# A change to a kernel

A Trainium2 kernel in raw Bass. Each change is traced through the code before it is run; then its result is given, and at the end why.

## The inputs

From the reference program:

~~~python
D_MODEL = 1024
BATCH = 1
SEQ = 512
DEPTH = 2
N_GROUPS = 4
GROUP_WIDTH = D_MODEL // N_GROUPS
D_MIX = N_GROUPS * GROUP_WIDTH
HEAD_DIM = 64
N_HEADS_G = GROUP_WIDTH // HEAD_DIM
RWKV_LORA = 32
RWKV_DECAY_SCALE = math.exp(-0.5)
RWKV_LNX_EPS = 64e-5
RWKV_IN = 3 * GROUP_WIDTH + 2 * RWKV_LORA
RWKV_COLS = RWKV_IN + GROUP_WIDTH
BRANCH_COLS = 4 * GROUP_WIDTH
W_IN_COLS = RWKV_COLS + 3 * BRANCH_COLS
CONV_WIDTH = 3
MOBA_BLOCK = 256
MOBA_TOPK = 3
MOBA_QBLOCK = 128
RET_CHUNK = 128
REL_BUCKETS = 32
REL_MAX_DIST = 128
NORM_EPS = 1e-6
kernel_name = "hymba_style_rwkv7_conv_moba_retnet_hybrid"
_drawn_inputs = setup_inputs
def setup_inputs(seed: int = 0) -> dict:
    key = jax.random.key(seed)
    ks = jax.random.split(key, 17)
    f32 = jnp.float32
    nrm = lambda k, shape: jax.random.normal(k, shape, f32)
    G, L = GROUP_WIDTH, RWKV_LORA
    return {
        "x": nrm(ks[0], (BATCH, SEQ, D_MODEL)),
        "norm_w": 1.0 + 0.02 * nrm(ks[1], (DEPTH, D_MODEL)),
        "w_in": nrm(ks[2], (DEPTH, D_MODEL, W_IN_COLS)) * D_MODEL ** -0.5,
        "w_out": nrm(ks[3], (DEPTH, D_MIX, D_MODEL)) * D_MIX ** -0.5,
        "rwkv_mu": jax.random.uniform(ks[4], (DEPTH, RWKV_IN), f32),
        "rwkv_w0": 0.5 * nrm(ks[5], (DEPTH, G)),
        "rwkv_w2": nrm(ks[6], (DEPTH, L, G)) * 0.5 * L ** -0.5,
        "rwkv_a0": 0.5 * nrm(ks[7], (DEPTH, G)),
        "rwkv_a2": nrm(ks[8], (DEPTH, L, G)) * 0.5 * L ** -0.5,
        "rwkv_k_k": 0.85 + 0.05 * nrm(ks[9], (DEPTH, G)),
        "rwkv_k_a": 1.0 + 0.05 * nrm(ks[10], (DEPTH, G)),
        "rwkv_r_k": 0.1 * nrm(ks[11], (DEPTH, N_HEADS_G, HEAD_DIM)),
        "rwkv_lnx_w": 1.0 + 0.02 * nrm(ks[12], (DEPTH, G)),
        "rwkv_lnx_b": 0.02 * nrm(ks[13], (DEPTH, G)),
        "conv_w": nrm(ks[14], (DEPTH, CONV_WIDTH, G)) * CONV_WIDTH ** -0.5,
        "rel_bias": 0.5 * nrm(ks[15], (REL_BUCKETS, N_HEADS_G)),
        "final_norm_w": 1.0 + 0.02 * nrm(ks[16], (D_MODEL,)),
    }
def setup_inputs(seed=0):
    import zlib
    import numpy as np
    out = dict(_drawn_inputs(seed))
    spreads = {}
    factors = {'rwkv_k_k': 8.0,
     'rwkv_lnx_w': 6.953,
     'rwkv_lnx_b': 6.882,
     'final_norm_w': 8.165,
     'rel_bias': 3.522}
    for name, (base, spread) in spreads.items():
        noise = np.random.default_rng([zlib.crc32(name.encode()), seed]).standard_normal(out[name].shape)
        drawn = base * np.exp(spread * noise) if base else spread * noise
        out[name] = __import__('jax').numpy.asarray(drawn.astype(out[name].dtype))
    for name, factor in factors.items():
        out[name] = (out[name] * factor).astype(out[name].dtype)
    return out
~~~

## The kernel

This version passes the check below. Parts that the changes do not touch are left out, as marked.

~~~python
import math
from contextlib import ExitStack
import numpy as np
import concourse.bass as bass
from concourse import mybir
F32 = mybir.dt.float32
F32R = mybir.dt.float32r
I32 = mybir.dt.int32
U8 = mybir.dt.uint8
ALU = mybir.AluOpType
ACT = mybir.ActivationFunctionType
AX_X = mybir.AxisListType.X
P = 128
DEPTH = 2
T = 512
# ... lines 16 to 18 left out
N = 64
NT = T // P
KT = D // P
CH = 64
NCH = T // CH
MATS = NT * HEADS
# ... lines 25 to 32 left out
RAW, HI, LO = 2, 4, 4
# ... lines 34 to 72 left out
def chunk_place(c):
    return c ^ 1 if c // 2 % 2 else c
def slot(t, h):
    return (t % 2 * (NT // 2) + t // 2) * HEADS + h
IMAGE = [(j, odd, c) for j in range(2 * HEADS) for odd in range(2) for c in range(2)]
def unit_blocks(u):
    out, at = [], 0
    for qb in PARTS[u % len(PARTS)]:
        out.append((qb, at, (qb + 1) * P))
        at += (qb + 1) * P
    return out
def unit_first(u):
    return sum(2 * len(PARTS[v % len(PARTS)]) for v in range(u))
def layer_steps():
    s = [("k_pair",)]
# ... lines 88 to 96 stand in the diff
    last = [("gate", "ret", 0), ("gate", "ret", 1)] + [("copy", j) for j in ("mq0", "mk0", "mq1", "mk1")] + [("gate", "moba", 0), ("gate", "moba", 1)]
    last += [("conv_c", 0), ("conv_c", 1), ("conv_h", 0), ("conv_h", 1), ("conv_b", 0), ("conv_b", 1), ("gate", "conv", 0), ("gate", "conv", 1)]
    slots = 2 * len(last)
    mid, after = [[] for _ in range(slots)], [[] for _ in range(slots)]
# ... lines 101 to 109 stand in the diff
        mid[i].append(step)
    for c in range(1, NCH - 1):
        mid[12 + c].insert(0, ("chain", c))
    after[9] += [("ret_root",), ("ret_recip", 0)]
    for u in range(UNITS + 1):
        if u > 0:
            mid[11 + 2 * u].append(("attend_turn", u - 1))
            after[11 + 2 * u].append(("attend_values", u - 1))
            if u % 3 == 0:
                after[11 + 2 * u].append(("attend_out", u // 3 - 1))
        if u < UNITS:
            after[11 + 2 * u].append(("attend_scores", u))
            mid[12 + 2 * u].append(("attend_norm", u))
    for i, step in [(10, ("ret_recip", 1)), (11, ("ret_recip", 2)), (12, ("ret_recip", 3)), (13, ("ret_finish", 0)), (14, ("ret_finish", 1)),
# ... lines 124 to 126 left out
    for i in range(slots):
        step, job = last[i // 2], project_name(last[i // 2])
# ... lines 129 to 134 left out
INV0 = 4
# ... lines 136 to 145 left out
def bank_jobs():
    turns = [(f"h{t}{a}", 4 + (2 * t + a) % 4, 1) for t in range(NT) for a in range(2)]
    pro = [("nw0", 2, 0), ("nw1", 3, 0)] + turns + [("params0", 4, 1), ("params1", 5, 1)]
    layer = []
    projections = []
    def proj(name, readers, bank=None):
# ... lines 152 to 156 left out
    def any6(name, readers=1, banks=(2, 3, 4, 5, 6, 7)):
        layer.append((name, banks[turn[0] % len(banks)], readers))
        turn[0] += 1
    for step in STEPS:
# ... lines 161 to 163 left out
        elif kind == "quarter":
            proj(step[1], 2 if "_g" in step[1] else 1)
        elif kind == "shift":
            proj(step[1], 2)
        elif kind == "copy":
            proj(step[1], 1)
        elif kind == "gate":
            proj(f"{step[1]}_g{step[2]}", 2)
        elif kind == "kk_square":
            any6("kk0"), any6("kk1")
        elif kind == "lora":
            for n in ("zw0", "za0", "zw1", "za1"):
                any6(n)
        elif kind == "bonus":
# ... lines 178 to 188 stand in the diff
        elif kind == "inverse_x":
            layer += [(f"x{step[1]}_0", 5, 1), (f"x{step[1]}_1", 6, 1)]
# ... lines 191 to 197 stand in the diff
            layer += [(f"pt{step[1]}_{hh}", 2 + hh, 1) for hh in range(2)]
        elif kind == "attend_values":
# ... lines 200 to 206 stand in the diff
            layer += [("g0", 5, 1), ("g1", 6, 1), ("h0", 7, 1), ("h1", 4, 1)]
        elif kind == "chunk_q":
            layer += [("q0", 6, 1), ("q1", 5, 1)]
        elif kind == "chunk_y1":
            layer += [("y0", 5, 1), ("y1", 6, 2)]
        elif kind == "chain":
            layer.append((f"chain{step[1]}", 7, 1))
        elif kind == "retain_scores":
            layer += [(f"rs{2 * step[1] + hh}", 2 + hh, 1) for hh in range(2)]
        elif kind == "retain_values":
            layer.append((f"ret_y{step[1]}", 4, 1))
# ... lines 218 to 229 left out
def trunk_kernel(nc, x, norm_w, w_in, w_out, rwkv_mu, rwkv_w0, rwkv_w2, rwkv_a0, rwkv_a2, rwkv_k_k,
# ... lines 231 to 239 left out
        for name, bank, readers in names:
# ... lines 241 to 246 left out
        bank, nf, nr, readers = place[part, name]
# ... lines 248 to 251 left out
    with ExitStack() as ctx:
        def sb(name, shape, dt=F32):
            return ctx.enter_context(nc.sbuf_tensor(name, shape, dt))
        bank = [ctx.enter_context(nc.psum_tensor(f"bank{i}", [P, 512], F32)) for i in range(8)]
# ... lines 256 to 261 left out
        PG = 1040
# ... lines 263 to 282 left out
        def const(name):
            a, b = COL[name]
            return cst[:, a:b]
        ident, head_mean = const("ident"), const("head_mean")
        one, norm_eps, lnx_eps = (units[:, i:i + 1] for i in range(3))
        R, K, V, TH, TA, KN, PI = (pair(i) for i in (0, 1, 2, 3, 4, 5, 7))
        Pd = pages[:, 6 * PG:7 * PG].rearrange("p (a c t) -> p a c t", a=2, c=NCH)
        AR = pages[:, 8 * PG:8 * PG + 2048].rearrange("p (x a t) -> p x a t", x=2, a=2)
# ... lines 291 to 295 left out
        rows = {n: page(i).rearrange("p (t c) -> p t c", t=NT)
                for n, i in (("bet", 13), ("kap", 14), ("v", 15), ("mv", 2), ("rv", 23), ("rk", 20))}
        SC = pages[:, 16 * PG:16 * PG + MATS * 256].rearrange("p (m c) -> p m c", m=MATS)
# ... lines 299 to 301 left out
        RQ, RK = pair(21), pair(22)
# ... lines 303 to 319 left out
        RSB, PB, PT = pair(1), pair(1), pair(10)
# ... lines 321 to 324 left out
        RST = half(24, 1)[:, 0:2 * 3 * N].rearrange("p (a c i) -> p a c i", a=2, c=NT - 1)
# ... lines 326 to 343 left out
        def at(name, layer, n=None):
            return s(name), layer * SIGNALS[name] + (SIGNALS[name] if n is None else n)
        def full(job, layer):
            b, nf, _, _ = locate(job, layer)
            return bank_full[b], nf + 1
        def read(job, layer, n=None):
            b, _, nr, readers = locate(job, layer)
            return bank_read[b], nr + (readers if n is None else n)
        def ps(job, layer):
            return bank[locate(job, layer)[0]]
        def done(job, layer):
            return bank_read[locate(job, layer)[0]]
        def head_rows(hh):
            return slice(64 * hh, 64 * hh + 64)
# ... lines 358 to 383 left out
        def _(sp):
            def load(dst, src, name):
                sp.dma_start(dst, src).then_inc(s(name), 16)
# ... lines 387 to 389 left out
            def load_weights(i):
                layer, j = divmod(i, n_stream)
                if i >= 2 + RAW:
                    sp.wait_ge(s("w_split"), i - RAW + 1)
                n = 2 * LORA if STREAM[j] == "wa" else P
                if j < len(TILES):
                    c = TILE_COLS[TILES[j]]
                    dst, src = w_raw[:, i % RAW, :, 0:n], w_in[layer, :, c:c + n]
                else:
# ... lines 399 to 401 left out
                    src = w_out[layer, k * P:(k + 2) * P, a * T:(a + 1) * T]
                sp.dma_start(dst, src.rearrange("(k p) c -> p k c", p=P)).then_inc(s(f"w_loaded{i % RAW}"), 16)
# ... lines 404 to 416 left out
            sp.wait_ge(s("par_clear"), 1)
# ... lines 418 to 431 left out
                    load(lora_w[r * LORA:(r + 1) * LORA], w[:, :, p * P:(p + 1) * P].rearrange("l k c -> k l c"), "const_b")
            def blocks_of(scratch):
                return bass.AP(scratch.tensor, 0, [[BLK * CH + BLK, P], [CH, BLK], [1, BLK]])
            def chunk_rows(scratch, c, first, n):
                return bass.AP(scratch.tensor, (2 * first + c) * PITCH, [[CH, CH], [2 * PITCH, n], [1, CH]])
            def clear_inverses():
                sp.wait_ge(s("zeros"), 1)
# ... lines 439 to 445 stand in the diff
                load(A_blk, blocks_of(a_scratch), "blocks_in")
            def inverses_back(layer):
                sp.wait_ge(*at("blocks_done", layer))
                sp.wait_ge(s("cleared"), 32)
                load(blocks_of(t_scratch), T_blk, "t_out")
                sp.wait_ge(*at("blocks_turned", layer))
                load(blocks_of(tt_scratch), TT_blk, "tt_out")
                sp.wait_ge(s("t_out"), 16 * (layer + 1))
                for image in range(2):
                    for r in range(2):
                        load(Ti[head_rows(r), image], chunk_rows(t_scratch, r, 2 * HEADS * (image ^ r), 2 * HEADS), "t_back")
                sp.wait_ge(s("tt_out"), 16 * (layer + 1))
# ... lines 458 to 460 left out
            def bias_out():
                sp.wait_ge(s("bias_rows"), 1)
                load(bias_scratch.rearrange("h q c -> q h c")[:, :, 0:DIST], bias_rows, "bias_out")
            def skew_bias():
                sp.wait_ge(s("bias_out"), 16)
# ... lines 466 to 468 left out
            for layer in range(DEPTH):
                while i < (layer + 1) * n_stream:
                    j = i - layer * n_stream
                    if j == len(TILES) + 4:
                        sp.wait_ge(*full("moba_y1", layer))
                        weight = norm_w[layer + 1] if layer < DEPTH - 1 else final_norm_w
                        load(norm_next, weight.partition_broadcast(P), "next_loaded")
                        for n, t in enumerate(ROW_ORDER):
                            sp.wait_ge(*at("y_split", layer, 2 * n + 2))
                            if layer > 0:
                                sp.wait_ge(s("x_spill"), 16 * NT * layer)
# ... lines 480 to 488 left out
                    if j == TILES.index("mk0"):
                        sp.wait_ge(*full("za1", layer))
# ... lines 491 to 495 left out
                if layer < DEPTH - 1:
# ... lines 497 to 499 left out
                    for t in range(NT):
                        sp.wait_ge(*read(f"o1_{t}", layer))
                        load(x_scratch[t], x_rows[:, t, :], "x_spill")
            for t in range(NT):
                for a in range(2):
                    sp.wait_ge(*at(f"h_rows{a}", DEPTH, t + 1))
                    sp.dma_start(out[0, t * P:(t + 1) * P, a * T:(a + 1) * T], h_rows(t, a)).then_inc(s("stored"), 16)
            sp.wait_ge(s("stored"), 16 * 2 * NT)
        @block.gpsimd
        def _(pool):
            pool.memset(zeros[:, 0:P], 0.0).then_inc(s("zero_block"), 1)
            for to, value in ((one, 1.0), (norm_eps, NORM_EPS), (lnx_eps, LNX_EPS)):
                pool.memset(to, value).then_inc(s("units"), 1)
# ... lines 513 to 517 left out
            for i in range(DEPTH * n_stream):
# ... lines 519 to 521 left out
                for a in range(2):
# ... lines 523 to 528 left out
                    elif high_on_pool(i):
                        pool.wait_ge(*raw_in(i, a))
                        pool.tensor_tensor(w_hi[:, i % HI, k, 0:n], raw, one.unsqueeze(2).to_broadcast([P, H, n]), ALU.mult).then_inc(s("w_high_pool"), 1)
# ... lines 532 to 542 left out
        def _(pe):
            mm = pe.matmul
            def begin(job, layer):
                b, nf, nr, _ = locate(job, layer)
                if nr > 0:
                    pe.wait_ge(bank_read[b], nr)
                return bank[b]
            def end(ins, job, layer):
                ins.then_inc(bank_full[locate(job, layer)[0]], 1)
# ... lines 552 to 573 left out
            for layer in range(DEPTH):
# ... lines 575 to 651 left out
                def wide(part, t):
# ... lines 653 to 670 left out
                def copy(job):
# ... lines 672 to 697 left out
                def bonus():
# ... lines 699 to 701 left out
                def to_rows(what):
                    src = {"v": V, "kap": PI, "bet": TA, "alp": AR[:, 0], "rk": RK}[what]
                    for p in range(2):
# ... lines 705 to 707 left out
                            pe.wait_ge(*read(f"v{p}", layer))
                        else:
                            pe.wait_ge(*at({"kap": "kappa", "bet": "beta", "alp": "alpha"}[what], layer))
                        b = begin(f"rows_{what}{p}", layer)
                        for t in range(NT):
                            ins = pe.transpose(b[:, t * P:(t + 1) * P], src[:, p, t * P:(t + 1) * P], ident)
                        end(ins, f"rows_{what}{p}", layer)
                def scores(t):
# ... lines 716 to 732 stand in the diff
                    else:
                        for g in range(2):
                            pe.wait_ge(*read(f"y{n // 2}_{g}", layer))
                    banks = [begin(f"x{n}_{g}", layer) for g in range(2)]
                    for j, odd, c in IMAGE:
                        r, o = head_rows(c), head_rows(c ^ odd if n == LEVELS[0] else odd)
                        ins = mm(banks[c][o, j * CH:(j + 1) * CH], SC[r, 2 * HEADS * odd + j, 128:192], Ti[r, c ^ odd, j, :], start=True, stop=True)
                        if j == 2 * HEADS - 1 and odd:
                            end(ins, f"x{n}_{c}", layer)
                def inverse_y(n):
# ... lines 743 to 746 left out
                    banks = [begin(f"y{n}_{g}", layer) for g in range(2)]
# ... lines 748 to 752 left out
                def inverse_yt(n):
                    for g in range(2):
                        pe.wait_ge(*read(f"x{n}_{g}", layer))
                        if n > LEVELS[0]:
                            pe.wait_ge(*read(f"yt{n // 2}_{g}", layer))
                    banks = [begin(f"yt{n}_{g}", layer) for g in range(2)]
# ... lines 759 to 765 left out
                def attend_scores(u):
# ... lines 767 to 770 left out
                    banks = [begin(f"s{u}_{hh}", layer) for hh in range(2)]
                    for qb, c0, w in unit_blocks(u):
                        last = qb == PARTS[u % len(PARTS)][-1]
                        for hh in range(2):
                            hr = head_rows(hh)
# ... lines 776 to 787 left out
                def attend_values(u):
                    p, part = divmod(u, len(PARTS))
                    if u == 0:
                        for t in range(NT):
                            pe.wait_ge(*read(f"wide{t}", layer))
                    for hh in range(2):
                        pe.wait_ge(*read(f"pt{u}_{hh}", layer))
                    yb = begin(f"moba_y{p}", layer) if part == 0 else ps(f"moba_y{p}", layer)
# ... lines 796 to 803 left out
                def chunk_b():
                    pe.wait_ge(*at("v_centred", layer))
                    banks = [begin(f"b{odd}", layer) for odd in range(2)]
# ... lines 807 to 812 left out
                def chunk_uw():
                    for q in range(2):
                        pe.wait_ge(*read(f"rows_alp{q}", layer))
                        pe.wait_ge(*read(f"b{q}", layer))
                        pe.wait_ge(*read(f"yt{LEVELS[-1]}_{q}", layer))
# ... lines 818 to 838 left out
                def by_chunk(what):
                    U, W = UW[:, :, 0, :], UW[:, :, 1, :]
                    banks = [begin(f"{what}{c}", layer) for c in range(2)]
# ... lines 842 to 889 left out
                def retain_state():
                    for t in range(NT):
                        pe.wait_ge(*read(f"wide{t}", layer))
# ... lines 893 to 900 left out
                    end(ins, "ret_state", layer)
                def retain_scores(p):
                    banks = [begin(f"rs{2 * p + hh}", layer) for hh in range(2)]
                    for c in range(NT):
                        ts = slice(c * P, (c + 1) * P)
                        for hh in range(2):
                            hr = slice(64 * hh, 64 * hh + 64)
                            ins = mm(banks[hh][:, ts], RK[hr, p, ts], RQ[hr, p, ts], start=True, stop=True)
                            if c == NT - 1:
                                end(ins, f"rs{2 * p + hh}", layer)
                def retain_values(p):
                    if p == 0:
                        pe.wait_ge(*at("ret_prefix", layer))
# ... lines 914 to 929 stand in the diff
                        pe.wait_ge(*at("ln_split", layer, p + 1))
                        split_mean(f"var{p}", p)
                def ret_stat():
                    for p in range(2):
                        pe.wait_ge(*at("ret_split", layer, p + 1))
                        split_mean(f"ret_ms{p}", p)
                def out_rows(q, ts):
# ... lines 937 to 972 left out
                run = dict(k_pair=k_pair, quarter=quarter, wide=wide, shift=shift, copy=copy, gate=gate, conv_c=conv_c, conv_h=conv_h,
                           conv_b=conv_b, kk_square=kk_square, lora=lora, bonus=bonus, to_rows=to_rows, scores=scores,
                           inverse_x=inverse_x, inverse_y=inverse_y, inverse_yt=inverse_yt, attend_scores=attend_scores,
# ... lines 976 to 982 left out
        def _(act):
# ... lines 984 to 991 left out
            for two in (0, 2):
# ... lines 993 to 999 left out
                if two == 0:
                    act.wait_ge(*raw_in(1, 0))
                    go(w_hi[:, 1, 0:KT // 2, :], raw_of(1, slice(0, KT // 2), P), ACT.Copy).then_inc(s("w_high_first"), 1)
            for l in range(DEPTH):
                act.wait_ge(*full(f"params{l}", -1))
                go(par[:, l, :], ps(f"params{l}", -1)[:, 0:N_ROWS], ACT.Copy).then_inc(done(f"params{l}", -1), 1)
# ... lines 1006 to 1016 left out
            for layer in range(DEPTH):
                def shift(job):
# ... lines 1019 to 1024 left out
                    if job == "wa":
                        go(WLOW, ps(job, layer)[n:2 * n, :], ACT.Copy).then_inc(done(job, layer), 1)
                        act.wait_ge(*read(job, layer))
                        go(dst[0:n], WSUM, ACT.Identity, scale=der[0:n, layer, c:c + 1]).then_inc(s("wa_scaled"), 1)
                    else:
                        go(dst[0:n], ps(job, layer)[0:n, :], ACT.Identity, scale=der[0:n, layer, c:c + 1]).then_inc(done(job, layer), 1)
# ... lines 1031 to 1039 left out
                def kk_norm():
                    for p in range(2):
                        act.wait_ge(*full(f"kk{p}", layer))
                        go(KN[:, p, :], ps(f"kk{p}", layer)[:, :], ACT.Sqrt, scale=64.0).then_inc(done(f"kk{p}", layer), 1)
# ... lines 1044 to 1050 left out
                def lora():
                    for p in range(2):
                        for z, dst, c in (("zw", TH, HW0), ("za", TA, HA0)):
                            act.wait_ge(*full(f"{z}{p}", layer))
                            go(dst[:, p, :], ps(f"{z}{p}", layer)[:, :], ACT.Tanh, scale=0.5, bias=der[:, layer, c + p:c + p + 1])\
                                .then_inc(done(f"{z}{p}", layer), 1)
                def decay_exp():
                    for p in range(2):
                        act.wait_ge(*at("decay_sum", layer, p + 1))
                        src = TH[:, p, :].rearrange("p (c t) -> p c t", t=CH)
                        go(Pd[:, p, :, 1:CH + 1], src, ACT.Exp, scale=-0.5 * DECAY).then_inc(s("decay_exp"), 1)
                        go(PI[:, p, :], TH[:, p, :], ACT.Exp, scale=0.5 * DECAY).then_inc(s("decay_exp"), 1)
# ... lines 1063 to 1067 left out
                def gate(group, p):
# ... lines 1069 to 1073 left out
                    go(XY[:, k, :], ps(job, layer)[:, :], ACT.Tanh, scale=0.5).then_inc(done(job, layer), 1)
                    weight_high(job, layer)
                def wide(part, t):
                    if (part, t) == (0, NT - 1):
                        tile_high(layer * len(STREAM) + STREAM.index("ret_g0"), (0,))
                def wide_out(t):
# ... lines 1080 to 1082 left out
                    act.wait_ge(*full(f"wide{t}", layer))
                    if t == 0:
                        for p in range(2):
                            act.wait_ge(*read(f"bonus{p}", layer))
                    for p in range(2):
                        c = wide_column(f"mv{p}", layer)
                        ins = go(rows["mv"][:, t, p * P:(p + 1) * P], ps(f"wide{t}", layer)[:, c:c + P], ACT.Copy)
                    ins.then_inc(done(f"wide{t}", layer), 1)
                    if t == NT - 1:
                        tile_high(i + 1)
                def copy(job):
                    if job == "rk1":
                        tile_high(layer * len(STREAM) + STREAM.index(WIDE[-1]), (0,))
                    act.wait_ge(*full(job, layer))
                    p = int(job[2])
                    if job == "rq0":
                        act.wait_ge(*at("kappa", layer))
# ... lines 1100 to 1106 stand in the diff
                        tile_high(layer * len(STREAM) + STREAM.index(WIDE[-1]), (1,))
                    else:
                        weight_high(job, layer)
                def to_rows(what):
                    for p in range(2):
                        job = f"rows_{what}{p}"
                        act.wait_ge(*full(job, layer))
                        src = ps(job, layer)[:, :]
                        if what == "alp":
                            for t in range(NT):
                                ins = go(BA[:, t * HEADS + 2 * p:t * HEADS + 2 * p + 2, 1, :],
                                         src[:, t * P:(t + 1) * P].rearrange("p (h n) -> p h n", h=2), ACT.Copy)
                            ins.then_inc(done(job, layer), 1)
                        else:
                            go(rows[what][:, :, p * P:(p + 1) * P], src.rearrange("p (t c) -> p t c", t=NT), ACT.Copy).then_inc(done(job, layer), 1)
# ... lines 1122 to 1129 left out
                def inverse_out(name, to):
                    for g in range(2):
                        act.wait_ge(*full(f"{name}_{g}", layer))
                        go(to[:, g], ps(f"{name}_{g}", layer)[:, :].rearrange("p (j c) -> p j c", j=2 * HEADS), ACT.Copy)\
                            .then_inc(done(f"{name}_{g}", layer), 1)
                def inverse_y(n):
                    inverse_out(f"y{n}", Ti)
                def inverse_yt(n):
# ... lines 1138 to 1146 left out
                def attend_turn(u):
                    w = sum(w for _, _, w in unit_blocks(u))
                    for hh in range(2):
                        act.wait_ge(*full(f"pt{u}_{hh}", layer))
                        go(PT[:, hh, 0:w], ps(f"pt{u}_{hh}", layer)[:, 0:w], ACT.Copy).then_inc(done(f"pt{u}_{hh}", layer), 1)
# ... lines 1152 to 1158 left out
                def conv_c(p):
# ... lines 1160 to 1162 left out
                    go(CU[:, p, 2:T + 2], ps(f"cc{p}", layer)[:, :], ACT.Copy).then_inc(done(f"cc{p}", layer), 1)
                    weight_high(f"cc{p}", layer)
                def chunk_b():
                    blocks = BA.rearrange("p (g o h) x i -> p o g h x i", o=2, h=HEADS)
                    for odd in range(2):
                        act.wait_ge(*full(f"b{odd}", layer))
                        go(blocks[:, odd, :, :, 0, :], ps(f"b{odd}", layer)[:, :].rearrange("p (g h c) -> p g h c", g=2, h=HEADS), ACT.Copy)\
                            .then_inc(done(f"b{odd}", layer), 1)
                def chunk_uw():
                    for t in range(NT):
                        act.wait_ge(*full(f"uw{t}", layer))
                        go(UW[:, t * HEADS:(t + 1) * HEADS, :, :],
                           ps(f"uw{t}", layer)[:, :].rearrange("p (m x i) -> p m x i", m=HEADS, x=2), ACT.Copy)\
                            .then_inc(done(f"uw{t}", layer), 1)
                def chunk_y():
                    act.wait_ge(*at("y_ret", layer))
                    for c in range(2):
                        act.wait_ge(*full(f"y{c}", layer))
                        rows_to, rows_from = (slice(0, P), slice(0, P)) if c == 0 else (head_rows(0), head_rows(1))
                        go(y_chunks[rows_to, :, c, :], ps(f"y{c}", layer)[rows_from, :].rearrange("p (n i) -> p n i", i=CH), ACT.Copy)\
                            .then_inc(done(f"y{c}", layer), 1)
                def retain_state():
# ... lines 1185 to 1188 left out
                    go(RST, ps("ret_state", layer)[:, 0:2 * (NT - 1) * N].rearrange("p (a c i) -> p a c i", a=2, c=NT - 1), ACT.Copy)\
                        .then_inc(done("ret_state", layer), 1)
                def retain_out(p):
                    act.wait_ge(*full(f"ret_y{p}", layer))
                    act.wait_ge(*full(f"bonus{p}", layer))
                    go(stat_hi[:, p, :], ps(f"ret_y{p}", layer)[:, :], ACT.Square).then_inc(s("ret_high"), 1)
                    go(RSQ[:, p, :], ps(f"ret_y{p}", layer)[:, :], ACT.Square).then_inc(s("ret_sq"), 1)
                    go(RY[:, p, :], ps(f"ret_y{p}", layer)[:, :], ACT.Copy).then_inc(done(f"ret_y{p}", layer), 1)
# ... lines 1197 to 1207 left out
                def ln_var():
                    for p in range(2):
                        act.wait_ge(*full(f"var{p}", layer))
                        go(LNS[:, p, :], ps(f"var{p}", layer)[:, :], ACT.Sqrt, bias=lnx_eps).then_inc(done(f"var{p}", layer), 1)
# ... lines 1212 to 1266 left out
        def _(dve):
            tt, ts, stt = dve.tensor_tensor, dve.tensor_scalar, dve.scalar_tensor_tensor
# ... lines 1269 to 1279 left out
            def low(t, layer, halves=(0, 1)):
                for a in halves:
                    dve.wait_ge(*at("h_hi", layer, 2 * t + a + 1))
                    place = (slice(None), slice(a * NT, (a + 1) * NT), slice(t * P, (t + 1) * P))
                    tt(act_lo[place], ps(f"h{t}{a}", layer - 1)[:, :].rearrange("p (k c) -> p k c", c=P), act_hi[place].bitcast(F32), ALU.subtract)\
                        .then_inc(done(f"h{t}{a}", layer - 1), 1)
# ... lines 1286 to 1288 left out
            for two in (0, 2):
                for t in (two, two + 1):
                    invert_root(t, 0)
                    for a in range(2):
                        stt(h_rows(t, a), half(17 + t, a), rms[:, t:t + 1], ps(f"nw{a}", -1)[:, :], ALU.mult, ALU.mult).then_inc(s(f"h_rows{a}"), 1)
# ... lines 1294 to 1305 left out
            for c, n, src, a, b in ((MUC, 7, MU, -1.0, 1.0), (HW0, 2, W0, 0.5, 0.0), (HA0, 2, A0, 0.5, 0.0),
                                    (KA2, 2, KAP, 0.5, 0.0), (KA1, 2, KAP, -0.5, 1.0)):
                ts(der[:, :, c:c + n], par[:, :, src:src + n], a, b, ALU.mult, ALU.add).then_inc(s("derived"), 1)
# ... lines 1309 to 1312 left out
            for layer in range(DEPTH):
                def pads():
                    dve.memset(Pd[:, :, :, 0:1], 1.0).then_inc(s("pads"), 1)
                def shift(job):
# ... lines 1317 to 1321 left out
                    if job == "wa":
                        tt(WSUM, b[0:n, :], WLOW, ALU.add).then_inc(done(job, layer), 1)
# ... lines 1324 to 1329 left out
                    stt(dst[0:n, 1:T], b[0:n, 0:T - 1], par[0:n, layer, c:c + 1], dst[0:n, 1:T], ALU.mult, ALU.add)\
                        .then_inc(done(job, layer), 1)
                    if layer == 0 and job in ("k0", "k1"):
                        bias_runs(int(job[1]))
                def stat_low(what, square):
                    for p in range(2):
                        dve.wait_ge(*at(f"{what}_high", layer, p + 1))
                        dve.wait_ge(*at({"kk": "kk_sq", "rkv": "rkv", "ret": "ret_sq", "ln": "ln_sq"}[what], layer, p + 1))
                        tt(stat_lo[:, p, :], square[:, p, :], stat_hi[:, p, :].bitcast(F32), ALU.subtract).then_inc(s(f"{what}_split"), 1)
# ... lines 1339 to 1342 left out
                def kk_unit(p):
# ... lines 1344 to 1346 left out
                    stt(KN[:, p, :], K[:, p, :], par[:, layer, KKP + p:KKP + p + 1], KN[:, p, :], ALU.mult, ALU.mult).then_inc(s("kk_unit"), 1)
                def decay_scan():
# ... lines 1349 to 1351 left out
                    for p in range(2):
                        dve.tensor_tensor_scan(TH[:, p, :], const("chunk_reset"), TH[:, p, :], 0.0, ALU.mult, ALU.add).then_inc(s("decay_sum"), 1)
                def factors(part):
                    flat = Pd.rearrange("p a c t -> p (a c) t")
                    chunks = lambda v: v.rearrange("p a (c t) -> p (a c) t", t=CH)
                    def placed(to, a, b, name):
                        to, a, b = (v.rearrange("p (b o x) t -> p b o x t", o=2, x=2) for v in (chunks(to), a, b))
                        tt(to[:, :, 0], a[:, :, 0], b[:, :, 0], ALU.mult).then_inc(s(name), 1)
                        for x in range(2):
                            tt(to[:, :, 1, 1 - x], a[:, :, 1, x], b[:, :, 1, x], ALU.mult).then_inc(s(name), 1)
# ... lines 1362 to 1370 left out
                    elif part == 1:
                        dve.wait_ge(*at("decay_exp", layer))
                        dve.wait_ge(s("dve_step"), n_step[0])
                        stt(TA, TA, -0.5, PI, ALU.mult, ALU.mult).then_inc(s("beta"), 1)
                        dve.wait_ge(*at("beta", layer))
                        tt(PI, K, PI, ALU.mult).then_inc(s("kappa"), 1)
# ... lines 1377 to 1380 left out
                    else:
                        placed(AR[:, 1], chunks(R), flat[:, :, 1:CH + 1], "rho")
                        mark(dve.tensor_copy(w_end[:].rearrange("p a c -> p (a c)").unsqueeze(2), flat[:, :, CH:CH + 1]))
                        dve.wait_ge(*at("rho", layer))
                        for p in range(2):
                            stt(R[:, p, :], R[:, p, :], par[:, layer, RKP + p:RKP + p + 1], K[:, p, :], ALU.mult, ALU.mult).then_inc(s("rkv"), 1)
                        stat_low("rkv", R)
                def bonus():
                    for p in range(2):
                        dve.wait_ge(*full(f"bonus{p}", layer))
                        stt(R[:, p, :], ps(f"bonus{p}", layer)[:, :], 64.0, V[:, p, :], ALU.mult, ALU.mult).then_inc(done(f"bonus{p}", layer), 1)
                def gate(group, p):
                    k = {"rwkv": 0, "conv": 2, "moba": 4, "ret": 6}[group] + p
                    job = f"{group}_g{p}"
                    dve.wait_ge(*read(job, layer, 1))
# ... lines 1396 to 1405 stand in the diff
                    if part == 0:
                        dve.wait_ge(s("blocks_in"), 16 * (layer + 1))
                        flat = T_blk.rearrange("p i j -> p (i j)")
                        link(dve.memset(flat, 0.0))
                        link(dve.memset(flat[:, ::BLK + 1], 1.0))
                    for i in range(*((1, 8), (8, 12), (12, BLK))[part]):
                        prod = AT_prod[:, 0:i, 0:i]
                        link(tt(prod, T_blk[:, 0:i, 0:i].rearrange("p j k -> p k j"), A_blk[:, 0:i, i].unsqueeze(1).to_broadcast([P, i, i]), ALU.mult))
# ... lines 1414 to 1420 left out
                def inverse_x(n):
                    dve.wait_ge(*at("eye_set", layer, LEVELS.index(n) + 1))
                    for g in range(2):
                        dve.wait_ge(*full(f"x{n}_{g}", layer))
                        dve.copy_predicated(Xe[n][:, g], mask(n), ps(f"x{n}_{g}", layer)[:, :].rearrange("p (j c) -> p j c", j=2 * HEADS))\
                            .then_inc(done(f"x{n}_{g}", layer), 1)
                def rotate(job):
# ... lines 1428 to 1437 left out
                    tt(dst, dst, raw, ALU.add).then_inc(s("rotated"), 1)
                def attend_scores(u):
# ... lines 1440 to 1442 left out
                    for hh in range(2):
# ... lines 1444 to 1447 left out
                        ins.then_inc(done(job, layer), 1)
                        dve.wait_ge(*read(job, layer))
                        for j, (_, c0, w) in enumerate(unit_blocks(u)):
                            n = 2 * hh + j
                            dve.tensor_reduce(row_max[:, n:n + 1], PB[:, hh, c0:c0 + w], AX_X, ALU.max, negate=True).then_inc(s("logit_max"), 1)
                def attend_norm(u):
                    e, n_q = unit_first(u), len(unit_blocks(u))
                    for hh in range(2):
# ... lines 1456 to 1458 left out
                        for j, (_, c0, w) in enumerate(unit_blocks(u)):
                            pb, n = PB[:, hh, c0:c0 + w], 2 * hh + j
                            ts(pb, pb, row_scale[:, n:n + 1], None, ALU.mult).then_inc(s("prob_norm"), 1)
                def attend_out(p):
                    dve.wait_ge(*full(f"moba_y{p}", layer))
                    finish_tile(4 + p, ps(f"moba_y{p}", layer)[:, :]).then_inc(done(f"moba_y{p}", layer), 1)
# ... lines 1465 to 1470 left out
                def conv_h(p):
                    dve.wait_ge(*full(f"ch{p}", layer))
                    dve.wait_ge(*read(f"cc{p}", layer))
                    tt(CU[:, p, 2:T + 2], CU[:, p, 2:T + 2], ps(f"ch{p}", layer)[:, :], ALU.mult).then_inc(done(f"ch{p}", layer), 1)
# ... lines 1475 to 1479 left out
                def conv_b(p):
                    dve.wait_ge(*full(f"cb{p}", layer))
                    tt(CA[:, p, :], CA[:, p, :], ps(f"cb{p}", layer)[:, :], ALU.mult).then_inc(done(f"cb{p}", layer), 1)
# ... lines 1483 to 1488 left out
                def chunk_gh():
                    we = w_end[:].rearrange("p a (t x) -> p a t x", x=2)
                    for c in range(2):
# ... lines 1492 to 1494 left out
                        ins.then_inc(done(f"g{c}", layer), 1)
                    for c in range(2):
# ... lines 1497 to 1499 left out
                        ins.then_inc(done(f"h{c}", layer), 1)
# ... lines 1501 to 1503 left out
                def chunk_q():
                    rho = AR[:, 1].rearrange("p a (b o x i) -> p a b o x i", o=2, x=2, i=CH)
                    for c in range(2):
                        dve.wait_ge(*full(f"q{c}", layer))
                        q = ps(f"q{c}", layer)[:, :].rearrange("p (a b o i) -> p a b o i", a=2, o=2, i=N)
                        for odd in range(2):
                            to = rho[:, :, :, odd, c ^ odd, :]
                            ins = tt(to, to, q[:, :, :, odd, :], ALU.add)
                        ins.then_inc(done(f"q{c}", layer), 1)
                def chain(c):
# ... lines 1514 to 1517 left out
                    ins.then_inc(done(f"chain{c}", layer), 1)
                def chunk_y():
                    dve.wait_ge(*full("y1", layer))
                    dve.tensor_copy(y_chunks[head_rows(1), :, 1, :], ps("y1", layer)[head_rows(0), :].rearrange("p (n i) -> p n i", i=CH)).then_inc(done("y1", layer), 1)
# ... lines 1522 to 1525 left out
                    tt(rows["rv"][:, t, :].rearrange("p (h n) -> p h n", h=HEADS), ps(f"wide{t}", layer)[:, c:c + G].rearrange("p (h n) -> p h n", h=HEADS),
                       decay[:, t, :].unsqueeze(2).to_broadcast([P, HEADS, N]), ALU.mult).then_inc(done(f"wide{t}", layer), 1)
# ... lines 1528 to 1679 left out
~~~

## The check

Each version is built for the chip and then run in the instruction-level simulator with its race detector on. The run must end, and the outputs must be finite and agree with the reference within bounds. A version can fail by a data race, a semaphore race, a deadlock, NaN or inf, wrong values, a read of memory that it has not written, or a refusal by the build. The simulator fills memory that was never written with NaN and refuses most reads of bytes that still belong to an earlier tile. The race detector takes semaphore waits and drains, with what follows from them, as order. Queue order serves between TensorE's matmuls and transposes, except in the row-tile case below; on another engine it does not order a compute instruction's write after an earlier compute instruction's read, whatever the distance. It also counts as data races, when nothing orders them, two engines on one PSUM bank and 32-partition quadrant, reads included; two matmuls from different row tiles of one tiling mode into one bank and quadrant; and two Pool instructions in which different Q7 cores both read or both write the same 16 partitions, the cores being counted from each operand's start partition. A wait on an engine's compute instruction covers its earlier compute instructions. Most reads of SBUF or PSUM bytes last written under another tensor's name are refused, padding included.

## Change 1, to the kernel above

~~~diff
--- before.py
+++ after.py
@@ -88,9 +88,9 @@
     s += [("shift", "k0"), ("shift", "k1"), ("kk_input",), ("shift", "wa"), ("shift", "r0"), ("kk_square",),
           ("kk_norm",), ("kk_unit", 0), ("lora_tanh",), ("shift", "r1"), ("kk_unit", 1), ("lora",), ("shift", "v0"), ("decay_scan",), ("shift", "v1"),
           ("decay_exp",), ("factors", 0), ("gate", "rwkv", 0), ("factors", 1), ("gate", "rwkv", 1), ("factors", 2)]
-    s += [("copy", "rq0"), ("copy", "rq1"), ("bonus",), ("rotate", "rq0"), ("scores", 0),
-          ("copy", "rk0"), ("rotate", "rq1"), ("scores", 1), ("copy", "rk1"), ("rotate", "rk0"), ("to_rows", "v"), ("scores", 2),
-          ("wide", 0, 0), ("wide", 0, 1), ("rotate", "rk1"), ("scores", 3), ("wide", 0, 2), ("wide", 0, 3),
+    s += [("copy", "rq0"), ("copy", "rq1"), ("bonus",), ("rotate", "rq0"),
+          ("copy", "rk0"), ("rotate", "rq1"), ("scores", 0), ("scores", 1), ("copy", "rk1"), ("rotate", "rk0"), ("to_rows", "v"), ("scores", 2),
+          ("scores", 3), ("wide", 0, 0), ("wide", 0, 1), ("rotate", "rk1"), ("wide", 0, 2), ("wide", 0, 3),
           ("to_rows", "kap"), ("to_rows", "bet"), ("block_rows", 0), ("wide", 1, 0), ("wide", 1, 1), ("wide_out", 0), ("wide_out", 1),
           ("to_rows", "alp"), ("block_rows", 1), ("wide", 1, 2), ("wide", 1, 3), ("wide_out", 2), ("wide_out", 3), ("to_rows", "rk"),
           ("block_rows", 2)]
@@ -101,9 +101,9 @@
     after[0] += [("retain_state",), ("retain_scores", 0)]
     after[1] += [("centre_v",), ("inverse_eye",)]
     after[2] += [("retain_values", 0), ("retain_out", 0), ("retain_scores", 1)]
-    after[4] += [("retain_values", 1), ("retain_out", 1)]
     after[5] += [("ret_low",)]
-    for i, step in [(3, ("chunk_b",)), (INV0, ("inverse_x", 16)), (INV0 + 1, ("inverse_y", 16)), (INV0 + 2, ("inverse_yt", 16)),
+    for i, step in [(INV0, ("inverse_x", 16)), (INV0, ("chunk_b",)), (INV0, ("retain_values", 1)), (INV0, ("retain_out", 1)),
+                    (INV0 + 1, ("inverse_y", 16)), (INV0 + 1, ("inverse_yt", 16)),
                     (INV0 + 3, ("inverse_x", 32)), (INV0 + 4, ("inverse_yt", 32)), (9, ("ret_stat",)), (10, ("chunk_uw",)),
                     (11, ("chunk_gh",)), (14, ("chunk_q",)), (17, ("chunk_y1",)),
                     (20, ("chunk_y",)), (21, ("ln_square",)), (22, ("ln_var",))]:
@@ -178,11 +178,10 @@
             any6("bonus0"), any6("bonus1")
         elif kind == "to_rows":
             for p in range(2):
-                any6(f"rows_{step[1]}{p}", 1, (2, 3, 4, 5, 6, 7) if step[1] == "v" else (4, 5, 6, 7))
+                any6(f"rows_{step[1]}{p}", 1, (2, 3) if step[1] == "v" else (4, 5, 6, 7))
         elif kind == "scores":
             for p in range(2):
-                for hh in range(2):
-                    any6(f"scores{step[1]}{p}{hh}", 1, (2, 3, 4, 5, 6, 7) if step[1] < 3 else (4, 5, 6, 7))
+                any6(f"scores{step[1]}{p}", 1, (2, 3, 4, 5, 6, 7) if step[1] < 2 else (4, 5, 6, 7))
         elif kind == "wide":
             if step[1] == 0:
                 proj(f"wide{step[2]}", 2, step[2])
@@ -191,7 +190,7 @@
         elif kind == "inverse_y":
             layer += [(f"y{step[1]}_0", 5, 1), (f"y{step[1]}_1", 6, 1)]
         elif kind == "inverse_yt":
-            layer += [(f"yt{step[1]}_0", 7, 1), (f"yt{step[1]}_1", 5, 1)]
+            layer += [(f"yt{step[1]}_0", 7, 1), (f"yt{step[1]}_1", 2, 1)]
         elif kind == "attend_scores":
             layer += [(f"s{step[1]}_{hh}", 2 + hh, 1) for hh in range(2)]
         elif kind == "attend_turn":
@@ -200,7 +199,7 @@
             if step[1] % len(PARTS) == 0:
                 layer.append((f"moba_y{step[1] // len(PARTS)}", 4, 1))
         elif kind == "chunk_b":
-            layer += [("b0", 5, 1), ("b1", 6, 1)]
+            layer += [("b0", 7, 1), ("b1", 3, 1)]
         elif kind == "chunk_uw":
             layer += [(f"uw{t}", (7, 5, 6, 4)[t], 1) for t in range(NT)]
         elif kind == "chunk_gh":
@@ -439,7 +438,7 @@
                 for scratch in (t_scratch, tt_scratch):
                     load(scratch.rearrange("m x -> (m x)").rearrange("(q y) -> q y", q=P), zeros, "cleared")
             def blocks_out(layer):
-                sp.wait_ge(*read("scores311", layer))
+                sp.wait_ge(*read("scores31", layer))
                 for c in range(2):
                     load(chunk_rows(a_scratch, c, 0, MATS), SC[head_rows(c), :, 128:192], "a_out")
                 sp.wait_ge(s("a_out"), 32 * (layer + 1))
@@ -716,17 +715,16 @@
                     if t == 0:
                         pe.wait_ge(*at("rho", layer))
                     for p in range(2):
-                        for hh in range(2):
-                            job = f"scores{t}{p}{hh}"
-                            b = begin(job, layer)
-                            hr = slice(64 * hh, 64 * hh + 64)
-                            for c in (2 * t, 2 * t + 1):
-                                cs = slice(c * CH, (c + 1) * CH)
-                                ps_ = slice(chunk_place(c) * CH, (chunk_place(c) + 1) * CH)
-                                o = b[64 * (c % 2):64 * (c % 2) + 64, :]
-                                mm(o[:, 0:128], PI[hr, p, cs], AR[hr, :, p, ps_], start=True, stop=True)
-                                ins = mm(o[:, 128:256], TA[hr, p, cs], AR[hr, :, p, ps_], start=True, stop=True)
-                            end(ins, job, layer)
+                        b = begin(f"scores{t}{p}", layer)
+                        for src, at_ in ((PI, 0), (TA, 128)):
+                            for hh in range(2):
+                                hr = head_rows(hh)
+                                for c in (2 * t, 2 * t + 1):
+                                    cs = slice(c * CH, (c + 1) * CH)
+                                    ps_ = slice(chunk_place(c) * CH, (chunk_place(c) + 1) * CH)
+                                    to = slice(256 * hh + at_, 256 * hh + at_ + 128)
+                                    ins = mm(b[head_rows(c % 2), to], src[hr, p, cs], AR[hr, :, p, ps_], start=True, stop=True)
+                        end(ins, f"scores{t}{p}", layer)
                 def inverse_x(n):
                     if n == LEVELS[0]:
                         pe.wait_ge(s("t_back"), 64 * (layer + 1))
@@ -914,16 +912,16 @@
                     for hh in range(2):
                         pe.wait_ge(*read(f"rs{2 * p + hh}", layer))
                     yb = begin(f"ret_y{p}", layer)
+                    for c in range(1, NT):
+                        ts = slice(c * P, (c + 1) * P)
+                        for hh in range(2):
+                            hr = slice(64 * hh, 64 * hh + 64)
+                            mm(yb[hr, ts], RST[hr, p, c - 1, :], RQ[hr, p, ts], start=c == 1, stop=False, skip_group_check=True)
                     for c in range(NT):
                         ts = slice(c * P, (c + 1) * P)
                         for hh in range(2):
                             h, hr = 2 * p + hh, slice(64 * hh, 64 * hh + 64)
-                            mm(yb[hr, ts], rows["rv"][:, c, h * N:(h + 1) * N], RSB[:, hh, ts], start=c == 0, stop=False, skip_group_check=True)
-                    for c in range(1, NT):
-                        ts = slice(c * P, (c + 1) * P)
-                        for hh in range(2):
-                            hr = slice(64 * hh, 64 * hh + 64)
-                            ins = mm(yb[hr, ts], RST[hr, p, c - 1, :], RQ[hr, p, ts], start=False, stop=c == NT - 1, skip_group_check=True)
+                            ins = mm(yb[hr, ts], rows["rv"][:, c, h * N:(h + 1) * N], RSB[:, hh, ts], start=False, stop=c == NT - 1, skip_group_check=True)
                     end(ins, f"ret_y{p}", layer)
                 def ln_var():
                     for p in range(2):
@@ -1100,7 +1098,7 @@
                     if job[:2] == "rk":
                         act.wait_ge(*at("rotated", layer, 1 + p))
                     if job in ("mq0", "mk0"):
-                        act.wait_ge(*full("scores311", layer))
+                        act.wait_ge(*full("scores31", layer))
                     dst = {"mq": MQ, "mk": MK}.get(job[:2], RRAW)[:, p, :]
                     go(dst, ps(job, layer)[:, :], ACT.Copy).then_inc(done(job, layer), 1)
                     if job == "rk1":
@@ -1396,10 +1394,10 @@
                     stt(XY[:, k, :], XY[:, k, :], 1.0, ps(job, layer)[:, :], ALU.add, ALU.mult).then_inc(done(job, layer), 1)
                 def scores(t):
                     for p in range(2):
-                        for hh in range(2):
-                            job = f"scores{t}{p}{hh}"
-                            dve.wait_ge(*full(job, layer))
-                            tt(SC[:, slot(t, 2 * p + hh), :], ps(job, layer)[:, 0:256], const("score_mask"), ALU.mult).then_inc(done(job, layer), 1)
+                        job = f"scores{t}{p}"
+                        dve.wait_ge(*full(job, layer))
+                        tt(SC[:, slot(t, 2 * p):slot(t, 2 * p) + 2, :], ps(job, layer)[:, :].rearrange("p (h c) -> p h c", h=2),
+                           const("score_mask").unsqueeze(1).to_broadcast([P, 2, 256]), ALU.mult).then_inc(done(job, layer), 1)
                 def mask(level):
                     return lmask[:, LEVELS.index(level), :].unsqueeze(1).to_broadcast([P, 2 * HEADS, CH])
                 def block_rows(part):
~~~

### Trace

1. The diff, in order:
   - `layer_steps`, first hunk: `("scores", 0)` moves behind `("rotate", "rq1")`, and `("scores", 3)` moves before the first `wide` steps.
   - `layer_steps`, second hunk: `retain_values`/`retain_out` for 1 leave `after[4]` for `mid[4]`, `chunk_b` goes from 3 to 4, and `inverse_yt` 16 from 6 to 5.
   - `bank_jobs`: `rows_v*` take banks 2 and 3. Scores jobs halve from four to two per t, and t = 2, 3 use banks 4 to 7. The second bank of every `yt` pair goes from 5 to 2. `b0`/`b1` go from 5, 6 to 7, 3.
   - SP `blocks_out` and ACT `copy` wait on `scores31` instead of `scores311`.
   - PE `scores`: both heads of a pair go into one bank, 256 columns per head.
   - PE `retain_values`: the state products come first and carry the start flag.
   - DVE `scores`: one `tt` for two heads, with a broadcast mask.

2. Step order. Could the moved steps starve one another? PE, ACT and DVE take their work from one `STEPS` list, and `bank_jobs` fills `layer` from the same list, so counts per bank follow the same order. `("scores", 0)` still follows `("factors", 2)`, which produces `rho`, and PE still waits `at("rho", layer)` at t = 0. `scores(3)` now precedes `wide(0, 0)`, and its DVE reader needs only the bank and the mask. No cycle shows in the printed lines; the bodies of `wide` and `rotate` are left out.

3. Names. `scores31` is the last job: t = 3, p = 1. DVE waits full on it and adds to its bank's read count. For t = 3, `SC` is written by `tt` at p = 0 and then p = 1 on DVE, and a wait on the later instruction covers the earlier ones. `blocks_out` therefore sees all of `SC`. The ACT wait `full("scores31")` means that PE has finished every scores matmul. Both replacements name an existing job of the right position.

4. DVE `scores`. Are the two slots adjacent? `slot(t, h)` ends in `+ h`, so for t = 0, p = 0 the slots are 0 and 1. For t = 3, p = 1 the base is (1·2 + 1)·4 = 12, giving slots 14 and 15. The output is [128, 2, 256], the bank's 512 columns are rearranged to [128, 2, 256], and the mask is broadcast to the same shape. One input is in PSUM and the mask is in SBUF, which is legal for VectorE. PE places head hh at columns 256·hh, PI at +0 and TA at +128, which matches the old slot layout. Every one of the 512 columns is written on partitions 0 to 127. The values land where the readers expect.

5. Start flags in PE `scores`. Each matmul has `start=True`, which clears written-bits over the bank and the quadrants it writes. The Trainium skill's page on PSUM says bits are cleared and data is not. Nothing accumulates here, so a later clear loses nothing.

6. PE `scores`, row tiles. The run for t = 0, p = 0, with b one bank:
   - PI, hh = 0, c = 0: source partitions 0 to 63, output partitions 0 to 63, columns 0 to 127.
   - PI, hh = 0, c = 1: source 0 to 63, output 64 to 127, same columns.
   - PI, hh = 1, c = 0: source partitions 64 to 127, output 0 to 63, columns 256 to 383.
   - PI, hh = 1, c = 1: source 64 to 127, output 64 to 127.
   - TA repeats the four at columns +128.
   Contraction is 64 rows and the stationary operand has 64 columns, so every one is a 64×64 tile in one tiling mode. Row tile 0 (hh = 0) and row tile 64 (hh = 1) both write quadrants 0 and 1 of one bank, and both write quadrants 2 and 3.

7. Does anything order these two row tiles? The loop has no `wait_ge` after `begin`, and the only increment is in `end` after the eighth matmul. Disjoint columns (0 to 127 against 256 to 383) might seem enough. The Trainium skill's page on PSUM says the opposite: two TensorE writes from different row tiles of one tiling mode into one bank and quadrant collide, with an error or silently wrong sums, and software must order them. The check counts such a pair and does not accept queue order across row tiles.

8. Did the old code have the same pair? There, hh selected its own job, `scores{t}{p}{hh}`, hence its own bank by the rotation in `any6`. In one bank all four matmuls had the same `hr`. The middle trip t = 1, p = 1 and the last t = 3, p = 1 of the new code repeat step 6 with other banks, so all eight jobs per layer carry the pair. `inverse_x` shows the contrast: `banks[c]` goes with `r = head_rows(c)`, one row tile per bank. The fault is new and does not depend on timing.

9. PE `retain_values`. The state product with c = 1, hh = 0 starts on partitions 0 to 63, and hh = 1 starts on 64 to 127. Each clears only its own quadrants. c = 2 and 3 find clear bits and overwrite. Then the rv products follow with start false: c = 0 overwrites clear columns 0 to 127, and c = 1 to 3 add. The sum is the same as before. Row tile hh writes only output half hh, so these 64-row products do not share a quadrant across row tiles. The rv products contract 128 rows, another mode. This rewrite closes.

10. Banks of the later steps. `b1` in bank 3 follows `rs3`, and `yt16_1` in bank 2 follows `rs2`; `begin` waits for their readers through the cumulative count. At INV0 the sequence is `x16` in 5, 6, then `b0` in 7, `b1` in 3, then `ret_y1` in 4. Next come `y16` in 5, 6 and `yt16` in 7, 2. The printed PE waits name reads by job and follow the new table. The first attention scores use banks 2 and 3 from slot 11, after these. The remaining parts of `chunk_b` and `inverse_yt` are left out, and nothing printed points to a fault there.

11. Weighing. Addressing, names, flags and bank counts hold. The merged scores bank puts row tiles 0 and 64 into the same bank and quadrants with nothing ordering them, first in `scores(0)` of layer 0, on every schedule. That comes before any possible effect of the later bank moves. The forecast is a data race in the form of a PSUM conflict between TensorE writes.

Verdict before the run: it fails with a data race (chance of passing: 4 in 100).

### Result

The version failed with a data race.

~~~text
PsumBankConflict: PSUM bank conflict (core 0): PE WRITE(bank4) and the earlier PE WRITE(bank4) both use PSUM bank 4, partitions 0-31, and nothing orders them: the earlier instruction is PE instruction #388 and engine PE is only synchronized with PE instructions through #335. PSUM collision: two Tensor Engine matmuls from different row tiles (stationary operands at SBUF partitions 0 and 64, tiling mode 64x64) write the same PSUM bank quadrant (partitions 0-63 and 0-63) without ordering. The PE array runs different row tiles of one tiling mode concurrently; on trn2 this is NRT error 1004 (PSUM_COLLISION) at 4 or more fp32 columns per matmul and silently wrong sums at 1-2 columns.
Prior Instruction I-1256 :  PE Matmult wait:S[bank4_read]>=4 out=[dt.float32@bank4_set:[[512, 64], [1, 128]]] in=[dt.float32@pages_set+8320:[[26000, 64], [1024, 2], [1, 64]], dt.float32@pages_set+7280:[[26000, 64], [1, 64]]] start_tensor_calc=True stop_tensor_calc=True tile_size=(64, 64) tile_position=(0, 0) 
Current Instruction I-1258 :  PE Matmult out=[dt.float32@bank4_set+256:[[512, 64], [1, 128]]] in=[dt.float32@pages_set+1672320:[[26000, 64], [1024, 2], [1, 64]], dt.float32@pages_set+1671280:[[26000, 64], [1, 64]]] start_tensor_calc=True stop_tensor_calc=True tile_size=(64, 64) tile_position=(64, 0) 
~~~

## Trying a fix

Steps 6 and 7 found this: in `bank4`, I-1256 at `tile_position=(0, 0)` and I-1258 at `(64, 0)` are PI's hh = 0 and hh = 1 products for c = 0. A repair must give each merged bank one row tile: pair the two p values of one hh.

~~~diff
--- before.py
+++ after.py
@@ -715,15 +715,15 @@
                     if t == 0:
                         pe.wait_ge(*at("rho", layer))
-                    for p in range(2):
-                        b = begin(f"scores{t}{p}", layer)
+                    for hh in range(2):
+                        b = begin(f"scores{t}{hh}", layer)
+                        hr = head_rows(hh)
                         for src, at_ in ((PI, 0), (TA, 128)):
-                            for hh in range(2):
-                                hr = head_rows(hh)
+                            for p in range(2):
                                 for c in (2 * t, 2 * t + 1):
                                     cs = slice(c * CH, (c + 1) * CH)
                                     ps_ = slice(chunk_place(c) * CH, (chunk_place(c) + 1) * CH)
-                                    to = slice(256 * hh + at_, 256 * hh + at_ + 128)
+                                    to = slice(256 * p + at_, 256 * p + at_ + 128)
                                     ins = mm(b[head_rows(c % 2), to], src[hr, p, cs], AR[hr, :, p, ps_], start=True, stop=True)
-                        end(ins, f"scores{t}{p}", layer)
+                        end(ins, f"scores{t}{hh}", layer)
                 def inverse_x(n):
                     if n == LEVELS[0]:
@@ -1394,8 +1394,8 @@
                     stt(XY[:, k, :], XY[:, k, :], 1.0, ps(job, layer)[:, :], ALU.add, ALU.mult).then_inc(done(job, layer), 1)
                 def scores(t):
-                    for p in range(2):
-                        job = f"scores{t}{p}"
+                    for hh in range(2):
+                        job = f"scores{t}{hh}"
                         dve.wait_ge(*full(job, layer))
-                        tt(SC[:, slot(t, 2 * p):slot(t, 2 * p) + 2, :], ps(job, layer)[:, :].rearrange("p (h c) -> p h c", h=2),
+                        tt(SC[:, slot(t, hh):slot(t, hh) + 3:2, :], ps(job, layer)[:, :].rearrange("p (h c) -> p h c", h=2),
                            const("score_mask").unsqueeze(1).to_broadcast([P, 2, 256]), ALU.mult).then_inc(done(job, layer), 1)
                 def mask(level):
~~~

All eight matmuls of a job now read partitions 64·hh onward, so one row tile fills each bank. Columns 256·p hold head 2p + hh, and the strided `SC` slice sends them to slots hh and hh + 2; the last pair is 13 and 15, inside 16. Job count, names and `scores31` as last job stay. The remaining risk is a second fault in the moved `chunk_b` or `inverse_yt`, whose bodies are partly left out; it weighs modestly. Chance of passing: 82 in 100.

The patched version passed the check.

The run confirms the cause: with one `hr` per bank the conflict is gone, and the moved `chunk_b` and `inverse_yt` brought up no second fault in the simulator; the patched version was not run on a chip. The patch cures the fault and adds no wait. It keeps the merged banks and the two-head `tt`, and gives up that a bank's two heads go to adjacent slots of `SC`. No other printed place needs mending. The fix text says that a repair must give each merged bank one row tile; that is too strict, because the rule is also met where the products of the two row tiles are ordered.

## Why change 1 failed

The rule that decides the case stands in the message, in the check's text and on the Trainium skill's PSUM page: different row tiles of one tiling mode may not write one bank and quadrant unordered, and disjoint columns do not help. Before the change, each head's own job and bank kept the two row tiles apart.

A chip would be harmed too: at 128 fp32 columns the skill page and the message give PSUM_COLLISION, error 1004 (not run).

The trace in hindsight. The forecast was right, and by the real cause. Steps 6 and 7 decided it, and step 8 adds the correct contrast with the old per-head bank. Step 2 on the engines' common list, and step 10 on `chunk_b` and `inverse_yt`, rested partly on left-out lines. The patched version keeps the reordered `retain_values` and the new banks for `b1` and `yt`, so the simulator accepts those together with the rest; neither was tested alone or run on a chip.

To carry over. When a change packs several small matmuls into one PSUM bank, list each one's stationary start partition and output quadrant: different row tiles of one tiling mode in one bank and quadrant conflict even at disjoint columns unless something orders them, and queue order does not. Packing results of the same row tile together avoids the pair.
